# A change to a kernel

A Trainium2 kernel in Tile. Each change is traced through the code before it is run; then its result is given, and at the end why.

## The inputs

From the reference program:

~~~python
D_MODEL = 1024
BATCH = 1
SEQ = 1024
DEPTH = 1
DEC_BATCH = 8
DEC_SEQ = 1
PAST_LEN = 8192
PAGE_SIZE = 128
GLA_HEADS = 4
GLA_DK = D_MODEL // 2 // GLA_HEADS
GLA_DV = D_MODEL // GLA_HEADS
GLA_KEY_WIDTH = GLA_HEADS * GLA_DK
GLA_VAL_WIDTH = GLA_HEADS * GLA_DV
GATE_RANK = 16
GATE_TAU = 16.0
CHUNK = 64
POOL_WINDOWS = (2, 4, 8, 16)
POOL_GROUPS = 4
POOL_WIDTH = D_MODEL
POOL_GROUP_DIM = POOL_WIDTH // POOL_GROUPS
POOL_HIST = max(POOL_WINDOWS) - 1
N_MEM = 256
XA_HEADS = 4
XA_HEAD_DIM = D_MODEL // XA_HEADS
XA_WIDTH = XA_HEADS * XA_HEAD_DIM
N_BRANCH = 3
BRANCH_WIDTH = D_MODEL
EPS = 1e-6
SPLITS = (GLA_KEY_WIDTH, GLA_KEY_WIDTH, GLA_VAL_WIDTH, GLA_VAL_WIDTH, GATE_RANK,
          POOL_WIDTH, POOL_WIDTH, XA_WIDTH, XA_WIDTH, N_BRANCH * D_MODEL)
N_IN = sum(SPLITS)
kernel_name = 'gla_pool_xattn_hybrid_step'
_drawn_inputs = setup_inputs
def setup_inputs(seed: int = 0) -> dict:
    key = jax.random.key(seed)
    ks = jax.random.split(key, 24)
    f32 = jnp.float32
    nrm = lambda kk, shape, scale: jax.random.normal(kk, shape, f32) * scale
    return {
        'x_prompt': nrm(ks[0], (BATCH, SEQ, D_MODEL), 1.0),
        'x_sample': nrm(ks[1], (DEC_BATCH, DEC_SEQ, D_MODEL), 1.0),
        'mem_prompt': nrm(ks[2], (BATCH, N_MEM, D_MODEL), 1.0),
        'cache_mem_k': nrm(ks[3], (DEPTH, DEC_BATCH, N_MEM, XA_HEADS, XA_HEAD_DIM), 1.0),
        'cache_mem_v': nrm(ks[4], (DEPTH, DEC_BATCH, N_MEM, XA_HEADS, XA_HEAD_DIM), 1.0),
        'state_gla': nrm(ks[5], (DEPTH, DEC_BATCH, GLA_HEADS, GLA_DK, GLA_DV), 1.0),
        'state_pool': nrm(ks[6], (DEPTH, DEC_BATCH, POOL_HIST, POOL_WIDTH), 1.0),
        'w_in': nrm(ks[7], (DEPTH, D_MODEL, N_IN), D_MODEL ** -0.5),
        'w_a2': nrm(ks[8], (DEPTH, GATE_RANK, GLA_KEY_WIDTH), GATE_RANK ** -0.5),
        'b_a': nrm(ks[9], (DEPTH, GLA_KEY_WIDTH), 0.1),
        'gla_gain': 1.0 + nrm(ks[10], (DEPTH, GLA_VAL_WIDTH), 0.1),
        'pool_w': nrm(ks[11], (DEPTH, POOL_GROUPS, POOL_GROUP_DIM, POOL_GROUP_DIM), POOL_GROUP_DIM ** -0.5),
        'pool_scale': 1.0 + nrm(ks[12], (DEPTH, POOL_WIDTH), 0.1),
        'w_mk': nrm(ks[13], (DEPTH, D_MODEL, XA_WIDTH), D_MODEL ** -0.5),
        'w_mv': nrm(ks[14], (DEPTH, D_MODEL, XA_WIDTH), D_MODEL ** -0.5),
        'w_branch': nrm(ks[15], (DEPTH, N_BRANCH, BRANCH_WIDTH, D_MODEL), BRANCH_WIDTH ** -0.5),
        'w_out': nrm(ks[16], (DEPTH, D_MODEL, D_MODEL), D_MODEL ** -0.5),
        'norm_gain': 1.0 + nrm(ks[17], (DEPTH, D_MODEL), 0.1),
        'final_gain': 1.0 + nrm(ks[18], (D_MODEL,), 0.1),
    }
def setup_inputs(seed=0):
    import zlib
    import numpy as np
    out = dict(_drawn_inputs(seed))
    spreads = {}
    factors = {}
    for name, (base, spread) in spreads.items():
        noise = np.random.default_rng([zlib.crc32(name.encode()), seed]).standard_normal(out[name].shape)
        drawn = base * np.exp(spread * noise) if base else spread * noise
        out[name] = __import__('jax').numpy.asarray(drawn.astype(out[name].dtype))
    for name, factor in factors.items():
        out[name] = (out[name] * factor).astype(out[name].dtype)
    return out
~~~

## The kernel

This version passes the check below. Parts that the changes do not touch are left out, as marked.

~~~python
import math
from contextlib import ExitStack
import concourse.bass as bass
import concourse.tile as tile
from concourse import mybir
from concourse.masks import make_identity
from concourse._compat import with_exitstack
F32 = mybir.dt.float32
F32R = mybir.dt.float32r
I32 = mybir.dt.int32
U8 = mybir.dt.uint8
BF16 = mybir.dt.bfloat16
AF = mybir.ActivationFunctionType
ALU = mybir.AluOpType
AX = mybir.AxisListType
P = 128
D = 1024
T = 1024
NS = 8
TT = T + NS
NK = D // P
NH = 4
DK = 128
DV = 256
NM = 256
EPS = 1e-6
TAU = 16.0
CH = ((0, 384), (384, 384), (768, 264))
HT = TT // 2
QT = HT // 2
CT = 256
GATE = 16
NE = 30
NR = 14
WORK_A, WORK_B = 493.0, 108.0
WINDOWS = (2, 4, 8, 16)
HIST = 15
O_Q, O_K, O_V, O_G, O_A, O_U, O_PG, O_XQ, O_XG, O_M = (
    0, 512, 1024, 2048, 3072, 3088, 4112, 5136, 6160, 7184)
EW = 1032
EXP_LN_SET = 6
@with_exitstack
def trunk_kernel(ctx: ExitStack, tc: tile.TileContext,
# ... lines 44 to 50 left out
    pool_w, pool_scale, w_mk, w_mv = pool_w[0], pool_scale[0], w_mk[0], w_mv[0]
    w_branch, w_out, norm_gain = w_branch[0], w_out[0], norm_gain[0]
    y_p, y_s = y_p[0], y_s[:, 0, :]
    o_mk, o_mv = (o[0, 0].rearrange("m h d -> m (h d)") for o in (o_mk, o_mv))
# ... lines 55 to 57 left out
    def exp_ln_table():
        load = nc.scalar.add_instruction(mybir.InstLoadActFuncSet(
            act_func_set_id=EXP_LN_SET, name=nc.get_next_instruction_name(), engine=nc.scalar.engine,
            ins=[], outs=[]))
        for i in table["others"]:
            tc.add_manual_dep(load.ins, i.ins.name, nosync, reason="table set")
        table["load"], table["others"] = load, []
    def act(out, x, func, **kw):
        i = nc.scalar.activation(out, x, func, **kw)
        if func in (AF.Sigmoid, AF.Silu):
            table["others"].append(i)
            for e in table["exps"]:
                tc.add_manual_dep(i.ins, e.ins.name, nosync, reason="table set")
        else:
            tc.add_manual_dep(i.ins, table["load"].ins.name, nosync, reason="table set")
            table["new"].append(i)
        return i
    def other_table():
        table["exps"], table["new"] = table["new"], []
    exp_ln_table()
    cp = ctx.enter_context(tc.tile_pool(name="cp", bufs=1))
    dr = ctx.enter_context(tc.tile_pool(name="dr", bufs=1, space=bass.MemoryType.DRAM))
    ep = ctx.enter_context(tc.tile_pool(name="ep", bufs=NE))
    wk = ctx.enter_context(tc.tile_pool(name="wk", bufs=1))
    ps = ctx.enter_context(tc.tile_pool(name="ps", bufs=1, space=bass.MemoryType.PSUM))
    ctx.enter_context(tc.manual_schedule(engines={nc.tensor.engine, nc.sync.engine}))
    def PX():
        return ps.tile([P, 512], F32, tag="px", name="px", bufs=6)
    def PZ():
        return ps.tile([P, 512], F32, tag="pz", name="pz", bufs=2)
    def shaped(t, shape):
        n = math.prod(shape)
        t = t[:, :n]
        if len(shape) == 2:
            t = t.rearrange("p (a b) -> p a b", a=shape[0])
        elif len(shape) == 3:
            t = t.rearrange("p (a b c) -> p a b c", a=shape[0], b=shape[1])
        return t
    def E(shape, dt=F32, name="e"):
        return shaped(ep.tile([P, EW], dt, tag="e", name=name), shape)
    def R(shape, dt=F32, name="r"):
        return shaped(wk.tile([P, 512], dt, tag="ring", name=name, bufs=NR), shape)
    def V(shape, dt=F32, name="v"):
        return shaped(wk.tile([P, 512], dt, tag="own", name=name, bufs=4), shape)
    def WS(shape, name="ws"):
        return shaped(wk.tile([P, 512], F32, tag="ws", name=name, bufs=2), shape)
    def RAW(name):
        return wk.tile([P, 4, CT], F32, tag="raw", name=name, bufs=3)
    def W2(name, dt=F32R):
        return wk.tile([P, 4, P], dt, tag="w2", name=name, bufs=8)
    def Q(name):
        return wk.tile([P, QT], F32, tag="q", name=name, bufs=5)
    def tiny(w, name="t", bufs=8):
        return wk.tile([P, 16], F32, tag="t", name=name, bufs=bufs)[:, :w]
    ident = cp.tile([P, P], F32, name="ident")
    make_identity(nc, ident)
    nmask = cp.tile([P, P], U8, name="nmask")
# ... lines 115 to 119 left out
    zeros = cp.tile([P, P], F32, name="zeros")
    nc.gpsimd.memset(zeros, 0.0)
    smask = cp.tile([P, CT], BF16, name="smask")
    nc.gpsimd.memset(smask, 1.0)
    nc.gpsimd.memset(smask.rearrange("p (c t) -> p c t", t=64)[:, :, 0:1], 0.0)
    epst = cp.tile([P, 4], F32, name="epst")
# ... lines 126 to 128 left out
    vec = cp.tile([P, 32], F32, name="vec")
    rows = R([P], name="rows")
    nc.vector.memset(rows, 0.0)
    def vectors():
        t = PX()
        nc.tensor.transpose(t[:, :32], rows[:32], ident[:32, :32])
        with tc.issue_after(last["r"].ins):
            nc.vector.tensor_copy(vec, t[:, :32])
    ngain, ggain, pscale, bav = vec[:, 0:8], vec[:, 8:16], vec[:, 16:24], vec[:, 24:28]
    rc = cp.tile([P, 4, 16], F32, name="rc")
# ... lines 139 to 145 left out
    sel = cp.tile([P, 4, NS], F32, name="sel")
# ... lines 147 to 152 left out
    pm = cp.tile([P, 2, NS, 32], F32, name="pm")
    nc.vector.memset(pm, 0.0)
    qm = pm[:, 0]
    w2 = cp.tile([P, 512], F32, name="w2")
    nc.vector.memset(w2, 0.0)
    ssq = cp.tile([P, 16], F32, name="ssq")
    nc.vector.memset(ssq, 1.0)
    smp = cp.tile([P, 33 * NS], F32, name="smp")
    brs = [cp.tile([P, NK, NS], F32, name=f"brs{n}") for n in range(3)]
    als = cp.tile([P, NS], F32, name="als")
    S_XQ, S_Q, S_K, S_V, S_U = 0, 8, 12, 16, 24
    def smp_of(j, n=1):
        return smp[:, NS * j:NS * (j + n)].rearrange("p (a b) -> p a b", a=n)
    def scratch(n, name, shape):
        return [dr.tile(list(shape), F32, name=f"{name}{i}") for i in range(n)]
    PAIR = (P, 4, HT)
    xq_scr, v_scr = scratch(NH, "xqs", (NS, 256)), scratch(NH, "vs", (NS, 256))
    acc_scr = [scratch(NK, f"acc{n}_", (P, TT)) for n in range(2)]
    mkv_scr = [scratch(NH, f"mkvs{o}", (P, 2, DV)) for o in range(2)]
    al_scr = scratch(2, "als", (P, HT))
    q_scr, k_scr, v_scr4 = (scratch(n, s, PAIR) for n, s in ((2, "qsc"), (2, "ksc"), (4, "vsc")))
# ... lines 174 to 178 left out
    def split(dst_hi, dst_lo, src, scale=None):
        if scale is None:
            last["hi"] = nc.scalar.activation(dst_hi, src, AF.Copy)
            last["lo"] = nc.vector.tensor_tensor(dst_lo, src, dst_hi.bitcast(F32), op=ALU.subtract)
        else:
            nc.scalar.activation(dst_hi, src, AF.Copy, scale=scale)
            nc.vector.scalar_tensor_tensor(dst_lo, src, scale, dst_hi.bitcast(F32), op0=ALU.mult, op1=ALU.subtract)
    def split_r(src, shape, name, scale=None):
        hi, lo = R(shape, F32R, name + "h"), R(shape, F32R, name + "l")
        split(hi, lo, src, scale)
        return hi, lo
    def split_in(x, shape, name, scale=None):
        hi, lo = R(shape, F32R, name + "h"), x.bitcast(F32R)
        split(hi, lo, x, scale)
        return hi, lo
    def mm3(out, lh, ll, rh, rl, start, stop, more=False):
        nc.tensor.matmul(out, lhsT=lh, rhs=rh, start=start, stop=False, skip_group_check=more)
        nc.tensor.matmul(out, lhsT=lh, rhs=rl, start=False, stop=False, skip_group_check=more)
        nc.tensor.matmul(out, lhsT=ll, rhs=rh, start=False, stop=stop, skip_group_check=more)
    def rstd_of(ssq, inv_n, parts=P, more=None):
        n = ssq.shape[-1]
        v = tiny(n, "rv")[:parts]
        r = tiny(n, "rr")[:parts]
        q = tiny(n, "rq")[:parts]
        if more is None:
            nc.vector.tensor_scalar(v, ssq, inv_n, EPS, op0=ALU.mult, op1=ALU.add)
# ... lines 205 to 212 left out
        return r
    xs_t = E([D], name="xs")[:NS]
    x_t, memx = [], []
    def load_x(tb):
        x_t.append(E([D], name=f"x{tb}"))
        nc.sync.dma_start(out=x_t[tb], in_=x_p[tb * P:(tb + 1) * P, :])
    wa = R([NK, 32], name="wa")
    nc.vector.memset(wa, 0.0)
    def small_loads():
        nc.gpsimd.dma_start(out=wa[:, :, :GATE], in_=w_in[:, O_A:O_A + GATE].rearrange("(k p) n -> p k n", p=P))
        for j in range(4):
            nc.gpsimd.dma_start(out=w2[32 * j:32 * j + GATE], in_=w_a2)
    ORDER = (2, 0, 1)
    class Pair:
        def __init__(self, src, dst, s0=None, gated=None):
            self.src, self.dst, self.s0, self.gated, self.raw = src, dst, s0, gated, [None, None]
        def load(self, i):
            raw = RAW("raw")
            nc.sync.dma_start(out=raw, in_=self.src.rearrange("(k p) n -> p k n", p=P)[:, 4 * i:4 * i + 4])
            self.raw[i] = raw
        def operands(self):
            lo, hi = self.raw
            a11, a12, a21, a22 = lo[:, :, :P], hi[:, :, :P], lo[:, :, P:], hi[:, :, P:]
            def of(x, y, op, s=None):
                s = wk.tile([P, 4, P], F32, tag="ws", name="ws", bufs=2) if s is None else s
                nc.vector.tensor_tensor(s, x, y, op=op)
                return s
            def parts(src, name):
                h, l = W2(name + "h"), W2(name + "l")
                split(h, l, src)
                return h, l
            yield parts(a11, "a11")
            yield parts(a12, "a12")
            s1 = of(a21, a22, ALU.add)
            s2 = of(s1, a11, ALU.subtract)
            yield parts(s2, "s2")
            yield parts(s1, "s1")
            yield parts(of(a11, a21, ALU.subtract), "s3")
            yield parts(of(a12, s2, ALU.subtract, s2), "s4")
            yield parts(a22, "a22")
    def cols_of(off):
        return w_in[:, off:off + 2 * P]
    pairs = []
    for off, dst, s0, n in ((O_XQ, xq_raw, S_XQ, 4), (O_Q, q_scr, S_Q, 2), (O_K, k_scr, S_K, 2),
                            (O_V, v_scr4, S_V, 4), (O_U, u_scr, S_U, 4)):
        pairs += [Pair(cols_of(off + 2 * P * j), dst[j], s0=s0 + 2 * j) for j in range(n)]
    for n in ORDER:
        pairs += [Pair(cols_of(O_M + n * D + 2 * P * j), m_scr[n][j]) for j in range(4)]
    for n, off in ((2, O_XG), (0, O_G), (1, O_PG)):
        pairs += [Pair(cols_of(off + 2 * P * j), br_scr[n][j], gated=(n, j)) for j in range(4)]
    NPAIR = len(pairs)
    seq = [(0, 0)]
    for i in range(NPAIR):
        seq += [(i, j) for j in range(1, 5)]
        if i + 1 < NPAIR:
            seq.append((i + 1, 0))
        seq += [(i, 5), (i, 6)]
    RIGHT = ("11", "21", "t2", "t1", "t3", "22", "t4")
    AHEAD = 3
    left, prep = {}, {"n": 0}
    def prepare(n):
        while prep["n"] < min(n + 1, len(seq)):
            i, j = seq[prep["n"]]
            p = pairs[i]
            if j == 0:
                p.gen = p.operands()
            left[i, j] = next(p.gen)
            if (i, j) == (0, 1):
                pairs[1].load(0)
            if j == 4 and i + 1 < NPAIR:
                pairs[i + 1].load(1)
            elif j == 6 and i + 2 < NPAIR:
                pairs[i + 2].load(0)
            prep["n"] += 1
    memT = []
    def mem_transposed():
        for k2 in range(NK // 2):
            t = PZ()
            for j in range(2):
                for a in range(2):
                    k = 2 * k2 + j
                    nc.tensor.transpose(t[:, j * NM + a * P: j * NM + (a + 1) * P], memx[a][:, k * P:(k + 1) * P], ident)
            memT.append(R([2, NM], name="memT"))
            nc.vector.tensor_copy(memT[k2].rearrange("p j m -> p (j m)"), t)
    def mem_weights(n):
        h, o = divmod(n, 2)
        if n == 0:
            raw = [RAW("wm") for _ in range(2)]
            for i in range(2):
                nc.sync.dma_start(out=raw[i], in_=w_mk[i * 512:(i + 1) * 512, :DV].rearrange("(k p) n -> p k n", p=P))
            return [raw[i // 2][:, 2 * (i % 2):2 * (i % 2) + 2] for i in range(4)]
        raw = [R([2, DV], name="wm") for _ in range(4)]
        for i in range(4):
            nc.sync.dma_start(out=raw[i], in_=(w_mk, w_mv)[o][i * 256:(i + 1) * 256, h * DV:(h + 1) * DV]
                              .rearrange("(k p) n -> p k n", p=P))
        return raw
    def mem_units():
        loads = [mem_weights(0)]
        yield
        loads.append(mem_weights(1))
        yield
        for n in range(2 * NH):
            h, o = divmod(n, 2)
            raw = loads.pop(0)
            if 0 < n < 2 * NH - 1:
                loads.append(mem_weights(n + 1))
            for a in range(2):
                t = PZ()
                for k in range(NK):
                    nc.tensor.matmul(t[:, :DV], lhsT=memT[k // 2][:, k % 2, a * P:(a + 1) * P],
                                     rhs=raw[k // 2][:, k % 2], start=k == 0, stop=k == NK - 1)
                m = Q("mkv")[:, :DV]
                if n + a == 0:
                    nc.vector.tensor_copy(m, t[:, :DV])
                elif n == 0:
                    with tc.issue_after(last["sc"].ins):
                        nc.vector.tensor_copy(m, t[:, :DV])
                else:
                    nc.scalar.activation(m, t[:, :DV], AF.Copy)
                nc.gpsimd.dma_start(out=(o_mk, o_mv)[o][a * P:(a + 1) * P, h * DV:(h + 1) * DV], in_=m)
                nc.gpsimd.dma_start(out=mkv_scr[o][h][:, a], in_=m)
                yield
    hA, hB = [], []
    def squares(ts, cols):
        jk = E([D], name="junk")
        for j, x in enumerate(ts):
            m = x.shape[0]
            with ExitStack() as order:
                for key in ("sq", "rr"):
                    if key in last:
                        order.enter_context(tc.issue_after(last[key].ins))
                last["sq"] = nc.scalar.activation(jk[:m], x, AF.Square, accum_out=ssq[:m, cols + j:cols + j + 1])
        return rstd_of(ssq[:, cols:cols + len(ts)], 1.0 / D)
    def scaled(x, r, on_act=False):
        m = x.shape[0]
        if on_act:
            nc.scalar.activation(x, x, AF.Copy, scale=r[:m])
        else:
            with ExitStack() as order:
                if "sc" in last:
                    order.enter_context(tc.issue_after(last["sc"].ins))
                last["sc"] = nc.vector.tensor_scalar(x, x, r[:m], None, op0=ALU.mult)
    def quarter_transposed(g, h, on_act):
        for k2 in range(NK // 2):
            if g % 2 == 0:
                h.append(E([2, HT], name=f"h{g // 2}{k2}"))
            t = PX()
            for j in range(2):
                k = 2 * k2 + j
                for a in range(2):
                    nc.tensor.transpose(t[:, j * 256 + a * P:j * 256 + (a + 1) * P],
                                        x_t[2 * g + a][:, k * P:(k + 1) * P], ident)
            c0 = (g % 2) * 256
            dst = h[k2][:, :, c0:c0 + 256]
            if k2 in on_act:
                for j in range(2):
                    with tc.issue_after(last["rr"].ins):
                        nc.scalar.activation(dst[:, j], t[:, j * 256:(j + 1) * 256], AF.Copy,
                                             scale=ngain[:, 2 * k2 + j:2 * k2 + j + 1])
            else:
                nc.vector.tensor_tensor(dst, t.rearrange("p (j t) -> p j t", j=2),
                                        ngain[:, 2 * k2:2 * k2 + 2, None].to_broadcast([P, 2, 256]), op=ALU.mult)
    def sample_columns(ts, i, h):
        tv = ts.rearrange("p (k b) -> p k b", b=NS)
        for k2 in range(4):
            nc.vector.tensor_tensor(h[k2][:, :, 512:HT], tv[:, 2 * k2:2 * k2 + 2, 4 * i:4 * i + 4],
                                    ngain[:, 2 * k2:2 * k2 + 2, None].to_broadcast([P, 2, 4]), op=ALU.mult)
    def gate_half(i, h):
        al = R([512], name="al")
        for c in range(2):
            t = PZ()
            for k in range(NK):
                j = k % 4
                nc.tensor.matmul(t[32 * j:32 * j + 32, :QT], lhsT=wa[:, k, :], rhs=h[k // 2][:, k % 2, c * QT:(c + 1) * QT],
                                 start=k < 4, stop=k >= 4)
            n = min(QT, 512 - c * QT)
            nc.scalar.activation(al[:, c * QT:c * QT + n], t[:, :n], AF.Copy)
            if n < QT:
                nc.scalar.activation(als[:, 4 * i:4 * i + 4], t[:, n:QT], AF.Copy)
        last["al"] = nc.gpsimd.dma_start(out=al_scr[i][:, :512], in_=al)
    ops = {}
    def operand(name, k, src):
        hi, lo = (E([2, HT], F32R, name=f"o{name}{k}{j}") for j in range(2))
        split(hi, lo, src)
        ops.setdefault(name, []).append((hi, lo))
    def product(acc, n, start):
        i, j = seq[n]
        lh, ll = left[i, j]
        for c in range(2):
            for k in range(4):
                hi, lo = ops[RIGHT[j]][k // 2]
                rh, rl = (x[:, k % 2, c * QT:(c + 1) * QT] for x in (hi, lo))
                mm3(acc[c][:, :QT], lh[:, k, :], ll[:, k, :], rh, rl, start and k == 0, k == 3, not start)
            yield c
    def run_product(n):
        i, j = seq[n]
        p = pairs[i]
        def saved(acc, c, name):
            r = Q(name)
            nc.scalar.activation(r, acc[c][:, :QT], AF.Copy)
            return r
        def piece(t, h, c):
            return t[:, h, c * QT:(c + 1) * QT]
        def diagonal(x, e):
            if e == 0:
                return x[:, 0:16].rearrange("p (a b) -> p a b", b=4)[:, 0:4:3]
            return x[:, 4:12].rearrange("p (a b) -> p a b", b=4)
# ... lines 420 to 432 left out
        def gate(t, h):
            if p.gated:
                act(t[:, h], t[:, h], AF.Silu)
        def mixed(e):
            if p.gated:
                n, g = p.gated
                for i in range(2):
                    ch, hf = divmod((0, 3, 1, 2)[2 * e + i], 2)
                    p.mix[e].append(loaded(mix_scr[n][g][:, ch, 512 * hf:512 * hf + 512], [512], "mix"))
        if j == 0:
            p.x = [PX() for _ in range(2)]
            p.r1, p.mix = [], ([], [])
            for c in product(p.x, n, True):
                p.r1.append(saved(p.x, c, "r1"))
                yield
        elif j == 1:
            y = [PX() for _ in range(2)]
            p.e1 = E([2, HT], name="c1")
            for c in product(y, n, True):
                nc.vector.tensor_tensor(piece(p.e1, 0, c), y[c][:, :QT], p.r1[c], op=ALU.add)
                if c:
                    gate(p.e1, 0)
                yield
        elif j == 2:
            p.r2 = []
            for c in product(p.x, n, False):
                p.r2.append(saved(p.x, c, "r2"))
                yield
        elif j == 3:
            p.z = [PX() for _ in range(2)]
            mixed(0)
            for c in product(p.z, n, True):
                yield
        elif j == 4:
            for c in product(p.x, n, False):
                r3 = saved(p.x, c, "r3")
# ... lines 469 to 472 left out
                yield
        elif j == 5:
            p.e2 = E([2, HT], name="c2")
            mixed(1)
# ... lines 477 to 481 left out
        else:
            for c in product(p.x, n, False):
# ... lines 484 to 486 left out
                else:
                    nc.scalar.activation(dst, p.x[c][:, :QT], AF.Copy)
                if c:
                    finish(p.e2, 1)
                yield
    def chunk_of(scr, c):
        return scr[:, c // 2:4:2, (c % 2) * CT:(c % 2 + 1) * CT]
    def mix_chunk(n, h, c):
        return mix_scr[n][h][:, :, c * CT:(c + 1) * CT]
    def loaded(src, shape, name, alloc=None):
        t = (alloc or R)(shape, name=name)
        nc.sync.dma_start(out=t, in_=src)
        return t
    def column0(t, d):
        return t.rearrange("p (i d j r) -> p i d j r", i=2, d=2, j=4)[:, :, d, :, 0]
    def perm8(ap):
        return ap.rearrange("p (i j) -> p i j", i=2)
    cross = {}
    def cross_load(h):
        cross["raw", h] = [loaded(mkv_scr[o][h], [2, DV], "mkv") for o in range(2)]
    def cross_memory(h):
        mk, mv = cross["raw", h]
        t = PZ()
        for i in range(2):
            for a in range(2):
                nc.tensor.transpose(t[:, i * NM + a * P:i * NM + (a + 1) * P], mk[:, a, i * P:(i + 1) * P], ident)
        cross["mk", h] = split_r(t.rearrange("p (i m) -> p i m", i=2), [2, NM], "mkT")
        cross["mv", h] = split_in(mv, [2, DV], "mvs")
    def cross_fetch(h, c):
        cross["xq", h, c] = loaded(chunk_of(xq_raw[h], c), [2, CT], "xq")
    def cross_queries(h, c):
        cross["q", h, c] = split_in(cross["xq", h, c], [2, CT], "xqs", 1.0 / 16.0)
    def cross_scores(h, c):
        xh, xl = cross["q", h, c]
        mh, ml = cross["mk", h]
        t = PZ()
        for j in range(2):
            for i in range(2):
                cs = slice(j * P, (j + 1) * P)
                mm3(t[:, j * NM:(j + 1) * NM], xh[:, i, cs], xl[:, i, cs], mh[:, i], ml[:, i], i == 0, i == 1)
        nm = tiny(2, "nm")
        nc.vector.tensor_reduce(nm, t.rearrange("p (j m) -> p j m", j=2), axis=AX.X, op=ALU.max, negate=True)
        p = R([2, NM], name="p")
        sm = tiny(2, "sm")
        for j in range(2):
            act(p[:, j], t[:, j * NM:(j + 1) * NM], AF.Exp, bias=nm[:, j:j + 1], accum_out=sm[:, j:j + 1])
        nc.vector.reciprocal(sm, sm)
        for j in range(2):
            nc.vector.tensor_scalar(p[:, j], p[:, j], sm[:, j:j + 1], None, op0=ALU.mult)
        cross["p", h, c] = p
    def cross_weights(h, c):
        p = cross["p", h, c]
        t = PZ()
        for a in range(2):
            for j in range(2):
                nc.tensor.transpose(t[:, (2 * a + j) * P:(2 * a + j + 1) * P], p[:, j, a * P:(a + 1) * P], ident)
        cross["pT", h, c] = split_r(t.rearrange("p (a t) -> p a t", a=2), [2, CT], "pT")
    def cross_values(h, c):
        ph, pl_ = cross["pT", h, c]
        vh, vl = cross["mv", h]
        g = R([2, CT], name="xo")
        t = PZ()
        for i in range(2):
            cs = slice(i * P, (i + 1) * P)
            for a in range(2):
                mm3(t[:, i * CT:(i + 1) * CT], vh[:, a, cs], vl[:, a, cs], ph[:, a], pl_[:, a], a == 0, a == 1)
        nc.scalar.activation(g, t.rearrange("p (i t) -> p i t", i=2), AF.Copy)
        nc.gpsimd.dma_start(out=mix_chunk(2, h, c), in_=g)
    def cross_scaled(h):
        xs = wk.tile([P, 16], F32, tag="xsq", name="xsq", bufs=2).rearrange("p (i b) -> p i b", i=2)
        nc.vector.tensor_scalar(xs, smp_of(S_XQ + 2 * h, 2), 1.0 / 16.0, None, op0=ALU.mult)
        cross["xs", h] = xs
    def cross_rows(h):
        xs = cross["xs", h]
        t = PZ()
        for i in range(2):
            nc.tensor.transpose(t[:NS, i * P:(i + 1) * P], xs[:, i], ident)
        qn = R([DV], name="qn")
        nc.scalar.activation(qn[:NS], t[:NS, :DV], AF.Copy)
        nc.gpsimd.dma_start(out=xq_scr[h], in_=qn[:NS])
    def cross_sample(h):
        if h == 0:
            cross_scaled(0)
            cross_rows(0)
            yield 1.2
            yield 0.5
            yield 0.5
        sc = wk.tile([P, 16], F32, tag="sc", name="sc", bufs=2)
        def fetch(b2):
            kc = [loaded(ck[2 * b2 + bb, :, h, :].rearrange("(a p) d -> p a d", p=P), [2, DV], "kc", V) for bb in range(2)]
            qb = V([2, DV], name="qb")
            nc.sync.dma_start(out=qb, in_=xq_scr[h][2 * b2:2 * b2 + 2].partition_broadcast(P))
            return kc, qb
        kcs, qb = fetch(0)
        yield 0.5
        yield 0.5
        for b2 in range(4):
            for bb in range(2):
                b, kc = 2 * b2 + bb, kcs[bb]
                for a in range(2):
                    nc.vector.tensor_tensor_reduce(kc[:, a, :], kc[:, a, :], qb[:, bb, :],
                                                   scale=1.0, scalar=0.0, op0=ALU.mult, op1=ALU.add,
                                                   accum_out=sc[:, a * NS + b:a * NS + b + 1])
            if b2 == 2 and h + 1 < NH:
                cross_scaled(h + 1)
            if b2 < 3:
                kcs, qb = fetch(b2 + 1)
                yield 1.2
            elif h + 1 < NH:
                cross_rows(h + 1)
            yield 1
        yield 0.5
        t = PZ()
        for a in range(2):
            nc.tensor.transpose(t[:NS, a * P:(a + 1) * P], sc[:, a * NS:(a + 1) * NS], ident)
        nm = tiny(1, "nm")[:NS]
        nc.vector.tensor_reduce(nm, t[:NS, :NM], axis=AX.X, op=ALU.max, negate=True)
        p = R([NM], name="ps")[:NS]
        sm = tiny(1, "sm")[:NS]
        act(p, t[:NS, :NM], AF.Exp, bias=nm, accum_out=sm)
        nc.vector.reciprocal(sm, sm)
        nc.vector.tensor_scalar(p, p, sm, None, op0=ALU.mult)
        yield 1.2
        yield 0.5
        t = PZ()
        for a in range(2):
            nc.tensor.transpose(t[:, a * NS:(a + 1) * NS], p[:, a * P:(a + 1) * P], ident[:NS, :NS])
        nc.vector.tensor_copy(pm[:, :, :, 0], t[:, :2 * NS].rearrange("p (a b) -> p a b", a=2))
        def own_values(i):
            return [loaded(cv[4 * i + j, :, h, :].rearrange("(a p) d -> p a d", p=P), [2, DV], "vc", V) for j in range(4)]
        vc = own_values(0)
        yield 1.2
        yield 0.5
        cs = R([2, DV], name="cs")
        for i in range(2):
            t = PZ()
            for a in range(2):
                for j in range(4):
                    nc.tensor.matmul(t[32 * j:32 * j + 32, :DV], lhsT=pm[:, a, 4 * i + j, :], rhs=vc[j][:, a, :],
                                     start=a == 0, stop=a == 1)
            nc.scalar.activation(cs[:, i], t[:, :DV], AF.Copy)
            vc = own_values(1) if i == 0 else None
            yield 1.2
            yield 0.5
            yield 0.5
        t = PZ()
        for i in range(2):
            for d in range(2):
# ... lines 635 to 638 left out
    def cross_steps():
        def scores(n):
            cross_scores(n // 4, n % 4)
        def memory(n):
            if n % 4 == 0:
                cross_memory(n // 4)
        def weights(n):
            cross_weights(n // 4, n % 4)
        def values(n):
            cross_values(n // 4, n % 4)
        samples = chain_of(cross_sample(h) for h in range(NH))
        cross_load(0)
        cross_memory(0)
# ... lines 652 to 655 left out
        for s in range(16 + 2):
            if s < 16:
# ... lines 658 to 661 left out
                if s + 2 < 16:
                    cross_fetch(*divmod(s + 2, 4))
            if s % 4 == 2 and s < 14:
                cross_load(s // 4 + 1)
            if s >= 1:
                yield next(samples, 0)
            if 0 <= s - 2:
                values(s - 2)
                yield 1.7
            if s >= 1:
                yield next(samples, 0)
            if s % 4 == 3 and s < 15:
                memory(s + 1)
                yield 2
            if 0 <= s - 1 < 16:
                weights(s - 1)
                yield 1.7
            for _ in range(3):
                if s >= 1:
                    yield next(samples, 0)
        yield from samples
    def chain_of(gens):
        for g in gens:
            yield from g
    gla = {}
    def gate_exps(t, w, h, z, m):
        nc.scalar.activation(z, t, AF.Abs, bias=bav[:, h:h + 1])
        nc.vector.tensor_scalar(m, t, bav[:, h:h + 1], 0.0, op0=ALU.add, op1=ALU.min)
        act(z, z, AF.Exp, scale=-1.0)
        act(z, z, AF.Ln, bias=one_c)
        nc.vector.tensor_tensor(m, m, z, op=ALU.subtract)
    def gla_load(h, c):
        alc = wk.tile([P, CT], F32, tag="alc", name="alc", bufs=2)
        nc.sync.dma_start(out=alc, in_=al_scr[c // 2][:, (c % 2) * CT:(c % 2 + 1) * CT])
        kq = R([2, CT], name="kq")
        for j, scr in enumerate((k_scr, q_scr)):
            nc.sync.dma_start(out=kq[:, j], in_=scr[h // 2][:, 2 * (h % 2) + c // 2, (c % 2) * CT:(c % 2 + 1) * CT])
        gla["in", h, c] = alc, kq
    def gla_gates(h, c):
        alc, kq = gla["in", h, c]
        t = PZ()
        nc.tensor.matmul(t[:, :CT], lhsT=w2[:, h * P:(h + 1) * P], rhs=alc, start=True, stop=True)
        bz = R([2, CT], name="bz")
        b, z = bz[:, 0], bz[:, 1]
# ... lines 706 to 708 left out
        dec = wk.tile([P, 4], F32, tag="dec", name="dec", bufs=3)
        d2 = dec.rearrange("p (c e) -> p c e", e=2)
        act(d2, bl, AF.Exp, scale=1.0 / TAU)
        decp = wk.tile([P, 2], F32, tag="decp", name="decp", bufs=3)
        nc.vector.tensor_tensor(decp, d2[:, :, 0], d2[:, :, 1], op=ALU.mult)
        blp = wk.tile([P, 4], F32, tag="blp", name="blp", bufs=2)
# ... lines 715 to 735 left out
        kq, kiqi, _ = gla["g", h, c]
# ... lines 737 to 745 left out
    def gla_recur(h, pr):
        c, cs = pr // 2, slice((pr % 2) * P, (pr % 2 + 1) * P)
        hi, lo = gla["w", h, pr]
        _, kiqi, decp = gla["g", h, c]
# ... lines 750 to 756 left out
        s2 = wk.tile([P, DV], F32, tag="st", name="st", bufs=2)
# ... lines 758 to 764 left out
        if pr % 2 == 0:
            sq = wk.tile([P, 2], F32, tag="sq", name="sq", bufs=3)
            gla["o", h, c] = R([2, DV], name="on"), sq
        on, sq = gla["o", h, c]
# ... lines 769 to 774 left out
    def gla_values(h, c):
        gla["v", h, c] = loaded(chunk_of(v_scr4[h], c), [2, CT], "v")
    def gla_out(h, c):
        on, _ = gla["o", h, c]
        g = R([2, CT], name="go")
        t = PZ()
        for i in range(2):
            for j in range(2):
                nc.tensor.transpose(t[:, i * CT + j * P:i * CT + (j + 1) * P], on[:, j, i * P:(i + 1) * P], ident)
        for i in range(2):
            nc.scalar.activation(g[:, i], t[:, i * CT:(i + 1) * CT], AF.Copy, scale=ggain[:, 2 * h + i:2 * h + i + 1])
        nc.gpsimd.dma_start(out=mix_chunk(0, h, c), in_=g)
    def gla_rows(h):
        t = PZ()
        for i in range(2):
            nc.tensor.transpose(t[:NS, i * P:(i + 1) * P], smp_of(S_V + 2 * h + i)[:, 0], ident)
        vs = R([DV], name="vs")
        nc.scalar.activation(vs[:NS], t[:NS, :DV], AF.Copy)
        nc.gpsimd.dma_start(out=v_scr[h], in_=vs[:NS])
    def gla_sample(h):
# ... lines 795 to 801 left out
        dec = wk.tile([P, NS], F32, tag="as", name="as", bufs=2)
# ... lines 803 to 806 left out
        def fetch(b0):
            s0 = loaded(st_gla[b0:b0 + 2, h].rearrange("b k v -> k b v"), [2, DV], "s0", V)
            vb = V([2, DV], name="vb")
            nc.sync.dma_start(out=vb, in_=v_scr[h][b0:b0 + 2].partition_broadcast(P))
            return s0, vb
        def states(b0, s0, vb):
            for i in range(2):
                b = b0 + i
                nc.scalar.activation(s0[:, i], s0[:, i], AF.Copy, scale=dec[:, b:b + 1])
                nc.vector.scalar_tensor_tensor(s0[:, i], vb[:, i], ks[:, b:b + 1], s0[:, i], op0=ALU.mult, op1=ALU.add)
            nc.gpsimd.dma_start(out=o_gla_s[b0:b0 + 2, h].rearrange("b k v -> k b v"), in_=s0)
            return s0
        os_ = R([2, DV], name="os")
        sq = wk.tile([P, 2], F32, tag="sqs", name="sqs", bufs=2)
# ... lines 821 to 851 left out
    def gla_steps():
        samples = chain_of(gla_sample(h) for h in range(NH))
        N = 16
# ... lines 855 to 889 left out
    HALO = 16
    def pool_steps():
        def group_fetch(g):
            raw = loaded(pool_w[g].rearrange("(k p) n -> p k n", p=P), [2, DV], "pwr", V)
            hist = V([DV], name="hist")
            nc.sync.dma_start(out=hist[:NS * HIST], in_=st_pool.rearrange("b j c -> (b j) c")[:, g * DV:(g + 1) * DV])
            return raw, hist
        fetched = group_fetch(0)
        for g, w in enumerate(WINDOWS):
            raw, hist = fetched
            pw = split_r(raw, [2, DV], "pw")
            fetched = group_fetch(g + 1) if g < 3 else None
            us = smp_of(S_U + 2 * g, 2)
            t = PZ()
            for i in range(2):
                nc.tensor.matmul(t[:, i * NS:(i + 1) * NS], lhsT=hist[:NS * HIST, i * P:(i + 1) * P],
                                 rhs=sel[:NS * HIST, g, :], start=True, stop=True)
            for i in range(2):
                nc.tensor.transpose(t[:NS, (1 + i) * P:(2 + i) * P], us[:, i], ident)
            f = tiny(16, "f8").rearrange("p (i b) -> p i b", i=2)
            ds = wk.tile([P, 2, NS], F32, tag="ds", name="ds", bufs=2)
            nc.vector.tensor_tensor(f, t[:, :2 * NS].rearrange("p (i b) -> p i b", i=2), us, op=ALU.add)
            nc.vector.scalar_tensor_tensor(ds, f, 1.0 / w, us, op0=ALU.mult, op1=ALU.subtract)
            hr = R([DV], name="hr")
            nc.scalar.activation(hr[:NS], t[:NS, P:3 * P], AF.Copy)
            nc.gpsimd.dma_start(out=o_pool_s[:, HIST - 1, g * DV:(g + 1) * DV], in_=hr[:NS])
            yield 3
            diffs, us_ = {}, {}
            def rows(c):
                c0 = (c % 2) * CT
                for i in range(2):
                    u = R([HALO + CT], name="u")
                    row = 2 * i + c // 2
                    if c == 0:
                        nc.gpsimd.memset(u[:, :HALO], 0.0)
                    elif c == 2:
                        nc.sync.dma_start(out=u[:, :HALO], in_=u_scr[g][:, row - 1, 512 - HALO:512])
                    if c % 2:
# ... lines 928 to 931 left out
            def windows(c):
                n = HALO + CT
                diff = R([2, CT], name="df")
                for i in range(2):
# ... lines 936 to 943 left out
                    if c == 0:
                        u0 = 16
                        f = tiny(16, "f")
                        nc.vector.tensor_tensor(f, s[:, HALO:HALO + 16], rc[:, g, :], op=ALU.mult)
                        nc.vector.tensor_tensor(diff[:, i, :16], f, u[:, HALO:HALO + 16], op=ALU.subtract)
                    nc.vector.scalar_tensor_tensor(diff[:, i, u0:], s[:, HALO + u0:], 1.0 / w, u[:, HALO + u0:],
                                                   op0=ALU.mult, op1=ALU.subtract)
                diffs[c] = split_r(diff, [2, CT], "df")
            def mixed(c):
                dh, dl = diffs[c]
                gt = R([2, CT], name="po")
                t = PZ()
                for i in range(2):
                    cs = slice(i * P, (i + 1) * P)
                    for k in range(2):
                        mm3(t[:, i * CT:(i + 1) * CT], pw[0][:, k, cs], pw[1][:, k, cs], dh[:, k], dl[:, k], k == 0, k == 1)
                for i in range(2):
                    nc.scalar.activation(gt[:, i], t[:, i * CT:(i + 1) * CT], AF.Copy, scale=pscale[:, 2 * g + i:2 * g + i + 1])
                nc.gpsimd.dma_start(out=mix_chunk(1, g, c), in_=gt)
            rows(0)
            rows(1)
            windows(0)
            t = PZ()
            for i in range(2):
                for k in range(2):
# ... lines 969 to 974 left out
            for c in range(4):
                if c < 3:
                    windows(c + 1)
                if c < 2:
                    rows(c + 2)
                mixed(c)
                yield 4 + g if c < 3 else 2
            t = PZ()
            for i in range(2):
                nc.tensor.transpose(t[:HIST, i * P:(i + 1) * P], us_[3, i][:, HALO + CT - HIST:HALO + CT], ident)
            hr = R([DV], name="hp")
            nc.scalar.activation(hr[:HIST], t[:HIST, :DV], AF.Copy)
            nc.gpsimd.dma_start(out=o_pool_p[:, g * DV:(g + 1) * DV], in_=hr[:HIST])
            yield 1
    memory = mem_units()
    def mix():
        yield from cross_steps()
        yield from gla_steps()
    class Stream:
        def __init__(self, steps, work, first, last):
            self.steps, self.work, self.first, self.last, self.done, self.over = steps, work, first, last, 0, False
        def run(self, slot):
            while self.done < self.work * (slot - self.first) / (self.last - self.first):
                cost = next(self.steps, None)
                if cost is None:
                    self.over = True
                    break
                self.done += cost
        def rest(self):
            self.done += sum(self.steps)
            assert abs(self.done - self.work) < 9, self.done
    streams = [Stream(mix(), WORK_A, 14 * 2, int(14 * 25.5)), Stream(pool_steps(), WORK_B, int(14 * 25.5), 14 * 36 - 6)]
    state = {"slot": 0}
    def fill():
        s = state["slot"] = state["slot"] + 1
        if s % 2 == 0:
            next(memory, None)
        elif s > 170:
            return
        streams[0].run(s)
        if streams[0].over:
            streams[1].run(s)
    def emit(n, ahead=AHEAD):
        prepare(n + ahead)
        if seq[n] == (28, 0):
            streams[0].rest()
            other_table()
        elif seq[n] == (36, 0):
            streams[1].rest()
        for _ in run_product(n):
            fill()
    for a in range(2):
        memx.append(E([D], name=f"memx{a}"))
        nc.sync.dma_start(out=memx[a], in_=mem[a * P:(a + 1) * P, :])
    next(memory)
    nc.sync.dma_start(out=xs_t, in_=x_s)
    for n, src in ((0, norm_gain), (8, gla_gain), (16, pool_scale), (24, b_a)):
        nc.gpsimd.dma_start(out=rows[n:n + src.shape[0] // P], in_=src.rearrange("(k p) -> k p", p=P))
    small_loads()
    for tb in range(4):
        load_x(tb)
    next(memory)
    pairs[0].load(0)
    for tb in range(4, 8):
        load_x(tb)
    pairs[0].load(1)
    mem_transposed()
    next(memory)
    ra = squares([xs_t] + x_t[:2], 0)
    vectors()
    scaled(x_t[0], ra[:, 1:2])
    scaled(x_t[1], ra[:, 2:3])
    rb = squares(x_t[2:4], 3)
    scaled(x_t[2], rb[:, 0:1])
    scaled(x_t[3], rb[:, 1:2])
    scaled(xs_t, ra[:, 0:1])
    next(memory)
    quarter_transposed(0, hA, (0, 1, 2))
    quarter_transposed(1, hA, (1, 3))
    ts = PZ()
    for k in range(NK):
        nc.tensor.transpose(ts[:, k * NS:(k + 1) * NS], xs_t[:, k * P:(k + 1) * P], ident[:NS, :NS])
    tss = brs[0].rearrange("p k b -> p (k b)")
    nc.vector.tensor_copy(tss, ts[:, :64])
    sample_columns(tss, 0, hA)
    operand("11", 0, hA[0])
    with tc.issue_after(last["hi"].ins), tc.issue_after(last["lo"].ins):
        prepare(0)
    with tc.issue_after(last["hi"].ins), tc.issue_after(last["lo"].ins):
        operand("11", 1, hA[1])
    next(memory)
    emit(0, 0)
    for k in range(2):
        operand("21", k, hA[k + 2])
    with tc.issue_after(last["hi"].ins), tc.issue_after(last["lo"].ins):
        prepare(1)
        for j in (4, 6):
            r = squares(x_t[j:j + 2], 4 + j)
            scaled(x_t[j], r[:, 0:1])
            scaled(x_t[j + 1], r[:, 1:2], True)
        prepare(3)
    gate_half(0, hA)
# ... lines 1077 to 1081 left out
    sample_columns(tss, 1, hB)
    next(memory)
    t2 = []
    for k in range(2):
        nc.vector.tensor_tensor(hA[k], hB[k], hA[k], op=ALU.subtract)
        t2.append(E([2, HT], name="t2"))
        nc.vector.tensor_tensor(t2[k], hB[k + 2], hA[k], op=ALU.subtract)
        operand("t2", k, t2[k])
    gate_half(1, hB)
    next(memory)
    for k in range(2):
        operand("t1", k, hA[k])
    emit(2, 1)
    next(memory)
    for k in range(2):
        nc.vector.tensor_tensor(hB[k], hB[k + 2], hB[k], op=ALU.subtract)
        operand("t3", k, hB[k])
    emit(3, 1)
    next(memory)
    for k in range(2):
        operand("22", k, hB[k + 2])
# ... lines 1103 to 1106 left out
    def branch_k(n, k):
        hi, lo = E([2, HT], F32R, name=f"bh{n}"), E([2, HT], F32R, name=f"bl{n}")
        for hf in range(2):
            row = br_scr[n][k // 2][:, 2 * (k % 2) + hf]
            raw = loaded(row[:, :512], [512], "brr")
            split(hi[:, hf, :512], lo[:, hf, :512], raw)
        nc.sync.dma_start(out=brs[n][:, k].rearrange("p (h b) -> p h b", h=2),
                          in_=br_scr[n][k // 2][:, 2 * (k % 2):2 * (k % 2) + 2, 512:HT])
        split(hi[:, :, 512:HT], lo[:, :, 512:HT], brs[n][:, k].rearrange("p (h b) -> p h b", h=2))
        return hi.rearrange("p h t -> p (h t)"), lo.rearrange("p h t -> p (h t)")
    units = [(o, n, d) for o, n in enumerate(ORDER) for d in range(NK)]
    inputs = {}
    def fetch(u):
        o, n, d = units[u]
        raw = RAW("wbr").rearrange("p a b -> p (a b)").rearrange("p (k n) -> p k n", k=NK)
        nc.sync.dma_start(out=raw, in_=w_branch[n][:, d * P:(d + 1) * P].rearrange("(k p) n -> p k n", p=P))
        w = []
        for i in range(2):
            h, l = W2("wbh"), W2("wbl")
            split(h, l, raw[:, 4 * i:4 * i + 4])
            w.append((h, l))
        sig = E([TT], name="sig")
        nc.sync.dma_start(out=sig.rearrange("p (h t) -> p h t", h=2), in_=m_scr[n][d // 2][:, 2 * (d % 2):2 * (d % 2) + 2])
        acc = None
        if o > 0:
            acc = E([TT], name="acc")
            nc.sync.dma_start(out=acc, in_=acc_scr[o - 1][d])
        inputs[u] = w, sig, acc
    br = []
    for n in range(5, len(seq)):
        for _ in range({7: 2, 5: 1, 4: 1, 3: 1, 2: 1, 1: 1}.get(len(seq) - n, 0)):
            br.append(branch_k(ORDER[0], len(br)))
        if n == len(seq) - 2:
            fetch(0)
        emit(n)
# ... lines 1142 to 1146 left out
    def mg_split(d, s):
        hi, lo = E([TT], F32R, name=f"mg{d}h"), E([TT], F32R, name=f"mg{d}l")
        split(hi, lo, s)
        mg[d] = hi, lo
        nc.gpsimd.tensor_copy(mgs[:, d, :NS].rearrange("p (h b) -> p h b", h=2),
                              s.rearrange("p (h t) -> p h t", h=2)[:, :, 512:HT])
# ... lines 1153 to 1173 left out
        ts = [PX() for _ in CH]
# ... lines 1175 to 1201 left out
    ORDERS = ((0, 1, 8, 2, 3, 4, 5, 6, 7), (0, 1, 2, 3, 8, 4, 5, 6, 7))
    rows_, sums = {}, {}
    for hf, order in enumerate(ORDERS):
        for tb in order:
            m = P if tb < 8 else NS
            if hf == 0:
                x = (E([D], name="y") if tb < 8 else RAW("ys").rearrange("p a b -> p (a b)"))[:m]
                nc.sync.dma_start(out=x, in_=x_p[tb * P:(tb + 1) * P] if tb < 8 else x_s)
                rows_[tb], sums[tb] = x, wk.tile([P, 4], F32, tag="yq", name="yq", bufs=9)[:m]
# ... lines 1211 to 1257 left out
_INS = ['x_prompt', 'x_sample', 'mem_prompt', 'cache_mem_k', 'cache_mem_v', 'state_gla', 'state_pool',
        'w_in', 'w_a2', 'b_a', 'gla_gain', 'pool_w', 'pool_scale', 'w_mk', 'w_mv', 'w_branch', 'w_out',
        'norm_gain', 'final_gain']
_OUTS = [((1, 1024, 1024), 'float32'), ((8, 1, 1024), 'float32'),
# ... lines 1262 to 1264 left out
def kernel(**inputs):
# ... lines 1266 to 1272 left out
    for name in _INS:
        a = _np.ascontiguousarray(inputs[name])
        arrays[f"in_{name}_dram"] = a
        args.append(nc.dram_tensor(f"in_{name}_dram", a.shape, _mybir.dt.from_np(a.dtype), kind="ExternalInput").ap())
    for i, (shape, dtype) in enumerate(_OUTS):
        dt = _mybir.dt.from_np(_np.dtype(dtype))
        args.append(nc.dram_tensor(f"out_{i}_dram", shape, dt, kind="ExternalOutput").ap())
# ... lines 1280 to 1284 left out
~~~

## The check

Each version is built for the chip and then run in the instruction-level simulator with its race detector on. The run must end, and the outputs must be finite and agree with the reference within bounds. A version can fail by a data race, a semaphore race, a deadlock, NaN or inf, wrong values, a read of memory that it has not written, or a refusal by the build. The simulator fills memory that was never written with NaN and refuses most reads of bytes that still belong to an earlier tile. Tile gives a tile its slot at its first write; tiles of one tag take their slots in the order in which the code first writes them, while other ready work may be reordered; a deadlock over slots is found when the kernel is built. The race detector takes semaphore waits and drains, with what follows from them, as order. Queue order serves between TensorE's matmuls and transposes, except in the row-tile case below; on another engine it does not order a compute instruction's write after an earlier compute instruction's read, whatever the distance. It also counts as data races, when nothing orders them, two engines on one PSUM bank and 32-partition quadrant, reads included; two matmuls from different row tiles of one tiling mode into one bank and quadrant; and two Pool instructions in which different Q7 cores both read or both write the same 16 partitions, the cores being counted from each operand's start partition. A wait on an engine's compute instruction covers its earlier compute instructions. Most reads of SBUF or PSUM bytes last written under another tensor's name are refused, padding included.

## Change 1, to the kernel above

~~~diff
--- before.py
+++ after.py
@@ -284,7 +284,7 @@
             elif j == 6 and i + 2 < NPAIR:
                 pairs[i + 2].load(0)
             prep["n"] += 1
-    memT = []
+    memT, memT_done = [], []
     def mem_transposed():
         for k2 in range(NK // 2):
             t = PZ()
@@ -311,10 +311,10 @@
         yield
         loads.append(mem_weights(1))
         yield
-        for n in range(2 * NH):
+        for n in range(NH):
             h, o = divmod(n, 2)
             raw = loads.pop(0)
-            if 0 < n < 2 * NH - 1:
+            if 0 < n < NH - 1:
                 loads.append(mem_weights(n + 1))
             for a in range(2):
                 t = PZ()
@@ -329,9 +329,41 @@
                         nc.vector.tensor_copy(m, t[:, :DV])
                 else:
                     nc.scalar.activation(m, t[:, :DV], AF.Copy)
-                nc.gpsimd.dma_start(out=(o_mk, o_mv)[o][a * P:(a + 1) * P, h * DV:(h + 1) * DV], in_=m)
-                nc.gpsimd.dma_start(out=mkv_scr[o][h][:, a], in_=m)
+                mem_stored(h, o, a, m)
                 yield
+        steps = [(o, k) for o in range(2) for k in range(NK)]
+        ahead = []
+        def stream():
+            o, k = steps[len(ahead)]
+            ahead.append(loaded((w_mk, w_mv)[o][k * P:(k + 1) * P, 512:], [512], "wms"))
+        memr = []
+        memT_done.append(True)
+        for k2, x in enumerate(memT):
+            memr.append(split_r(x, [2, NM], "memT"))
+            if k2 % 2:
+                stream()
+        parts = {0: split_r(ahead[0], [512], "wms")}
+        for n, (o, k) in enumerate(steps):
+            if k == 0:
+                ts = [PZ() for _ in range(2)]
+            if len(ahead) < len(steps):
+                stream()
+            if n + 1 < len(steps):
+                parts[n + 1] = split_r(ahead[n + 1], [512], "wms")
+            wh, wl = parts.pop(n)
+            for a in range(2):
+                mh, ml = (x[:, k % 2, a * P:(a + 1) * P] for x in memr[k // 2])
+                mm3(ts[a], mh, ml, wh, wl, k == 0, k == NK - 1)
+            if k == NK - 1:
+                for a in range(2):
+                    for h in range(2):
+                        m = Q("mkv")[:, :DV]
+                        nc.scalar.activation(m, ts[a][:, h * DV:(h + 1) * DV], AF.Copy)
+                        mem_stored(2 + h, o, a, m)
+            yield
+    def mem_stored(h, o, a, m):
+        nc.gpsimd.dma_start(out=(o_mk, o_mv)[o][a * P:(a + 1) * P, h * DV:(h + 1) * DV], in_=m)
+        nc.gpsimd.dma_start(out=mkv_scr[o][h][:, a], in_=m)
     hA, hB = [], []
     def squares(ts, cols):
         jk = E([D], name="junk")
@@ -1007,10 +1039,8 @@
     state = {"slot": 0}
     def fill():
         s = state["slot"] = state["slot"] + 1
-        if s % 2 == 0:
+        if s % 2 == 0 or memT_done:
             next(memory, None)
-        elif s > 170:
-            return
         streams[0].run(s)
         if streams[0].over:
             streams[1].run(s)
~~~

### Trace

1. The hunks, in order.
   - `memT, memT_done = [], []`: one new Python list, no memory.
   - The loop in `mem_units` shrinks from 8 to 4 units (heads 0 and 1), with the `mem_weights` lookahead bound at `NH - 1`.
   - The two stores move into `mem_stored`. A new part handles heads 2 and 3: `memr` (8 tiles of tag "ring"), `ahead` and `parts` (ring), two `PZ` banks held over 8 steps, four `Q` tiles per projection, `mm3` on F32R, and 16 yields.
   - `fill`: `next(memory)` at every slot once `memT_done` is non-empty; the early return for odd slots above 170 goes.

2. Names and indices. `mem_stored` and `loaded` are defined after `mem_units` in the same function, but the generator first calls them once the driver resumes it, after both definitions. Weight lookahead: `loads` starts with 0 and 1; n=1 adds 2, n=2 adds 3, n=3 adds none, so each `pop(0)` finds its entry. The new part has 16 steps, and `stream` indexes by `len(ahead)`. Two streams run in the `k2` loop (1 and 3). At step n the length becomes n+3, so `ahead[n + 1]` exists; at n=13 it reaches 16, then the guard stops it. At n=15 no split is made and `parts.pop(15)` takes the last pair.

3. Shapes. `w_mk[k*P:(k+1)*P, 512:]` is 128 x 512, matching `[512]`. The columns are heads 2 and 3, stored as `2 + h` from `ts[a][:, h*DV:(h+1)*DV]`. `mh` is `[128,128]`, `wh` is `[128,512]`, and the output is 512 fp32 columns, exactly the one bank the Trainium skill's PSUM page allows per matmul. Contraction row k*128+p meets `memr[k // 2][:, k % 2]`, the same layout as `memT[k // 2][:, k % 2]`. The indices agree.

4. Operand dtype: all `mm3` operands come from `split_r`, which writes F32R hi and lo tiles through ACT and DVE. The source `ahead` tile is F32, written by DMA under its own name. hi.hi + hi.lo + lo.hi drops only lo.lo, the scheme `cross_scores` uses for its results. Precision gives no cause for failure.

5. When does the new part begin? Calls to `next(memory)`: 1 and 2 load weights; 3 and 4 do n=0; call 5 does n=1, a=0; slot 2 in `emit(0, 0)` is call 6. Lines 1077 to 1081 are left out; taking them to hold the first product's emit gives call 7 at slot 4. After `sample_columns(tss, 1, hB)` is call 8, after `gate_half(1, hB)` call 9, slot 6 call 10 (n=3, a=1). The call after `emit(2, 1)` is the 11th and runs the splits and step 0. Slots 7 and 8 do steps 1 and 2, the explicit call step 3, then each slot one step: step 7 at slot 12, step 15 at slot 20. A shift of one or two from unseen lines changes little.

6. Are the `mkv_scr` writes traced before their reads? `streams[0]` has first = 28 and runs nothing until slot 29. The last `mem_stored` is near slot 20, so `cross_load(2)` and `cross_load(3)` follow the writes in code, and Tile tracks the DRAM tiles. Closed by `Stream(mix(), WORK_A, 14 * 2, ...)`.

7. Does the ring of 14 suffice? At call 11 the four `memT` tiles remain; `wa` had its last read in `gate_half(1, hB)`, and the n=3 weights are read by earlier PE work. Live count:
   - `memr[0]`: 4+2=6, then 5 after `memT[0]` dies.
   - `memr[1]`: 7, then 6; `ahead[0]`: 7.
   - `memr[2]`: 9, then 8; `memr[3]`: 10, then 9; `ahead[1]`: 10.
   - `parts[0]`: 12, then 11; `ahead[2]`: 12; `parts[1]`: 14, then 13.

   So step 0 peaks at exactly 14. Middle step 5: 8 `memr` + `parts[5]` 2 + `ahead[6]` + `ahead[7]` + `parts[6]` 2 = 14, provided `parts[4]` is gone; step 4's matmuls precede it in PE order. Step 15 needs only 4.

8. Can that exact fit close a cycle? Sync keeps code order, so the DMA of `ahead[n + 2]` may wait for `parts[n - 1]` to die. That death needs only step n-1's matmuls, whose operands were loaded earlier on sync. Pair loads queued behind the DMA feed only later products. Another ring user holding a tile between slots 7 and 20 would break the fit; `operand`, `prepare` and the printed part of `run_product` use E, W2, ws, raw and Q, and `mixed` loads only for gated pairs (28 onward). Lines 1103 to 1106 and `finish` are left out and carry no weight here.

9. Two `PZ` banks held over 8 steps: does anyone else need PZ meanwhile? `gate_half(1, hB)` precedes call 9; cross work starts at slot 29; printed products use PX. At step 8 two new PZ tiles wait for the four ACT copies of step 7. The groups sit in separate banks, one `start` each at k=0, so the zero region clearing described on the Trainium skill's PSUM page does not reach across them.

10. The `Q` tag, 5 slots: around slot 12 the product is `(1, 0)`, with two `r1` tiles of pair 1 and up to two `r2` of pair 0 alive: four. One slot remains for four `m` tiles in turn. Each `m` dies after its two gpsimd DMAs into DRAM, which need no later PE work, so the copies proceed serially, PZ frees, and step 8 starts. Near slot 20, product `(1, 2)` holds at most the two `r2`. No cycle.

11. Removed return in `fill`: after slot 170 streams also run on odd slots. `run` compares `done` with a budget linear in the slot, so work moves at most about one slot earlier; `rest` still closes both streams before products 28 and 36. Odd slots up to 170 already ran streams. Is ring pressure with `mixed` worse? Its two tiles are alive at even slots also (after `(i, 3)`, c=1), so their peak holding is unchanged, though pool steps meet it in a different phase; `rows`, `windows` and `finish` are partly left out. Pool running early is barred by `first` = 357, and `u_scr` pairs 12 to 15 finish near slot 224.

12. Engine hazards: no explicit semaphore is added, gpsimd receives only DMAs, and every new cross-engine read goes through tracked tiles. Nothing in the change adds a row-tile pair or a second engine in an open bank.

13. Weighing: no certain fault was found. The riskiest access is the write of `parts[n + 1]` at 14 of 14 ring slots, closed by `wh, wl = parts.pop(n)` being consumed by in-order matmuls a step earlier; next is the held PZ pair, free of printed competitors before slot 29. What doubt remains is a slot deadlock, from those exact fits or the shifted stream phase. The forecast is a pass.

Verdict before the run: it passes the check (chance of passing: 77 in 100).

### Result

The version passed the check.

## Why change 1 passed

A near version deadlocked:

~~~text
DeadlockException: Deadlock detected!
Tile a11h_1573 (needed by I-1575, InstActivation from kernel.py::181) is waiting for a slot of tag 'w2' of pool 'wk' (bufs=8); all of that tag's slots are held by a12h_1317, a12l_1318, s1h_1410, s1l_1411, s2h_1367, s2l_1368, s3h_1501, s3l_1502.
Tile pz_1458 (needed by I-1459, InstMatmult from kernel.py::543) is waiting for a slot of tag 'pz' (without tag= or offset=, a tile's tag is its name) of pool 'ps' (bufs=2); all of that tag's slots are held by pz_1210, pz_1211.
If the tiles on a line above must be live at the same time, raise bufs= for their tag or give some of them another tag.
  line 1303, in kernel: with _tile.TileContext(nc) as tc:
~~~

From that version to this one:

~~~diff
--- before.py
+++ after.py
@@ -285,5 +285,5 @@
                 pairs[i + 2].load(0)
             prep["n"] += 1
-    memT = []
+    memT, memT_done = [], []
     def mem_transposed():
         for k2 in range(NK // 2):
@@ -338,4 +338,5 @@
             ahead.append(loaded((w_mk, w_mv)[o][k * P:(k + 1) * P, 512:], [512], "wms"))
         memr = []
+        memT_done.append(True)
         for k2, x in enumerate(memT):
             memr.append(split_r(x, [2, NM], "memT"))
@@ -584,7 +585,10 @@
         nc.scalar.activation(g, t.rearrange("p (i t) -> p i t", i=2), AF.Copy)
         nc.gpsimd.dma_start(out=mix_chunk(2, h, c), in_=g)
+    def cross_scaled(h):
+        xs = wk.tile([P, 16], F32, tag="xsq", name="xsq", bufs=2).rearrange("p (i b) -> p i b", i=2)
+        nc.vector.tensor_scalar(xs, smp_of(S_XQ + 2 * h, 2), 1.0 / 16.0, None, op0=ALU.mult)
+        cross["xs", h] = xs
     def cross_rows(h):
-        xs = tiny(16, "xs").rearrange("p (i b) -> p i b", i=2)
-        nc.vector.tensor_scalar(xs, smp_of(S_XQ + 2 * h, 2), 1.0 / 16.0, None, op0=ALU.mult)
+        xs = cross["xs", h]
         t = PZ()
         for i in range(2):
@@ -595,4 +599,5 @@
     def cross_sample(h):
         if h == 0:
+            cross_scaled(0)
             cross_rows(0)
             yield 1.2
@@ -615,4 +620,6 @@
                                                    scale=1.0, scalar=0.0, op0=ALU.mult, op1=ALU.add,
                                                    accum_out=sc[:, a * NS + b:a * NS + b + 1])
+            if b2 == 2 and h + 1 < NH:
+                cross_scaled(h + 1)
             if b2 < 3:
                 kcs, qb = fetch(b2 + 1)
@@ -1032,6 +1039,7 @@
     state = {"slot": 0}
     def fill():
-        s = state["slot"] = state["slot"] + 2
-        next(memory, None)
+        s = state["slot"] = state["slot"] + 1
+        if s % 2 == 0 or memT_done:
+            next(memory, None)
         streams[0].run(s)
         if streams[0].over:
@@ -1045,6 +1053,5 @@
             streams[1].rest()
         for _ in run_product(n):
-            pass
-        fill()
+            fill()
     for a in range(2):
         memx.append(E([D], name=f"memx{a}"))
~~~

The weakest point is `ts = [PZ() for _ in range(2)]`: each pair takes both slots of tag "pz" for 8 memory steps, and TensorE is scheduled manually, in code order.

In the near version `fill` did `state["slot"] + 2` and one `next(memory, None)` per product. By the printed calls, with one emit each for products 1 and 4 in the left-out lines, memory step 15 would come at product 16. But `streams[0]` (first = 28) starts doing work at slot 30, after product 14, with memory at step 13 and the second pair open. `cross_memory(0)` then asks for a PZ. Its transpose precedes, in PE order, the matmuls that must finish before the pair can be released. The message fits: `pz_1458`, needed by an InstMatmult, waits for slots held by `pz_1210, pz_1211`. Counting lines from the hunk header puts that InstMatmult at `cross_memory`'s transpose. The `w2` wait for `a11h_1573` is likely a consequence of the stalled PE.

Here `memT_done.append(True)`, `if s % 2 == 0 or memT_done:` and `fill()` at each product yield run one memory step per slot: step 15 falls at slot 20, before the stream's first work at slot 29. The rule, from the code and the message, is that when all of a tag's slots are held, their releases must not all sit behind the waiter in PE order.

On a chip. No chip run of this version is shown, and a pass in the simulator leaves that open.

The trace in hindsight. The forecast was right. Step 9 decided it, resting on step 5's slot count: both PZ slots are held until about slot 20 and cross work starts at slot 29. No step's conclusion was found false, but step 11 misnames a point: `if seq[n] == (28, 0):` and `elif seq[n] == (36, 0):` close the streams before the first products of pairs 28 and 36, not before products 28 and 36. The recounts agree: 14 ring tiles at steps 0 and 5, 4 at step 15, `ahead` reaching 16 at n=13. Step 5 assumed an emit in left-out lines; steps 8, 10 and 11 also met left-out code. The pass settles the ring fit, the Q fit and the shifted stream phase for this build.

To carry over. When a side generator holds every slot of a PSUM tag across several yields on a manually ordered TensorE, count the slot at which its last holding step is emitted. Compare that with the first slot at which another stream asks for the same tag.
